# A change to a kernel

A Trainium2 kernel in raw Bass. Each change is traced through the code before it is run; then its result is given, and at the end why.

## The inputs

From the reference program:

~~~python
D_MODEL = 1024
BATCH = 1
SEQ = 512
DEPTH = 1
DEC_BATCH = 8
DEC_SEQ = 8
PAST_LEN = 2048
PAGE_SIZE = 128
HEAD_DIM = 64
D_ATTN = D_MODEL // 2
N_HEADS = D_ATTN // HEAD_DIM
N_KV_HEADS = N_HEADS // 4
GQA_GROUP = N_HEADS // N_KV_HEADS
KV_DIM = N_KV_HEADS * HEAD_DIM
N_BRANCH = 3
CMP_LEN = 32
CMP_STRIDE = 16
CMP_HIDDEN = HEAD_DIM
SEL_BLOCK = 64
N_SEL = 16
WINDOW = 512
ROT_DIM = HEAD_DIM // 4
ROPE_THETA = 500000.0
D_CONV = D_MODEL - D_ATTN
CONV_W = 3
D_MIX = D_ATTN + D_CONV
D_FF = ((8 * D_MODEL + 3 * 256 - 1) // (3 * 256)) * 256
N_IN = D_ATTN + 2 * N_BRANCH * KV_DIM + N_BRANCH * N_HEADS + 3 * D_CONV
Q_BLOCK = 64
EPS = 1e-6
NEG_INF = -1e30
SEL_BONUS = 1e3
kernel_name = 'hymba_nsa_shortconv_adaln_step'
~~~

The reference program's inputs, by name, type and shape:

~~~text
x_prompt: float32 [1, 512, 1024]
x_sample: float32 [8, 8, 1024]
cache_k_cmp: float32 [1, 160, 128, 2, 64]
cache_v_cmp: float32 [1, 160, 128, 2, 64]
cache_k_slc: float32 [1, 160, 128, 2, 64]
cache_v_slc: float32 [1, 160, 128, 2, 64]
state_k_win: float32 [1, 8, 512, 2, 64]
state_v_win: float32 [1, 8, 512, 2, 64]
state_conv: float32 [1, 8, 2, 512]
page_table: int32 [8, 16]
c_prompt: float32 [1, 1024]
c_sample: float32 [8, 1024]
w_ada: float32 [1, 1024, 6144]
b_ada: float32 [1, 6144]
ln1_g: float32 [1, 1024]
w_in: float32 [1, 1024, 2840]
q_norm_g: float32 [1, 64]
k_norm_g: float32 [1, 3, 64]
pe_cmp: float32 [1, 32, 64]
w_ck1: float32 [1, 2048, 64]
w_ck2: float32 [1, 64, 64]
w_cv1: float32 [1, 2048, 64]
w_cv2: float32 [1, 64, 64]
w_conv: float32 [1, 3, 512]
attn_out_g: float32 [1, 512]
conv_out_g: float32 [1, 512]
w_o: float32 [1, 1024, 1024]
ln2_g: float32 [1, 1024]
w_gu: float32 [1, 1024, 5632]
w_down: float32 [1, 2816, 1024]
~~~

## The kernel

This version passes the check below. Parts that the changes do not touch are left out, as marked.

~~~python
from contextlib import ExitStack
import concourse.bass as bass
import numpy as np
from concourse import mybir
ALU = mybir.AluOpType
ACT = mybir.ActivationFunctionType
AX = mybir.AxisListType.X
F32 = mybir.dt.float32
F32R = mybir.dt.float32r
I32 = mybir.dt.int32
U32 = mybir.dt.uint32
D = 1024
SEQ, NB, NQ = 512, 8, 8
TS = NB * NQ
TOK = SEQ + TS
HALF = TOK // 2
HD, NH, NKV, G = 64, 8, 2, 4
# ... lines 18 to 23 left out
NFT = NF // 128
NC1 = 30
NSEL_FREE = 13
LIFT, TIE = 2.0 ** 64, 1e-30
EPS = 1e-6
NEG = -1e30
QS = HD ** -0.5
WR = 4
CR = 4
TM = [128, 128, 128, 128, TS]
WIDE = TOK + TS
DN_ORDER = (4, 0, 1, 2, 3)
DN_KC = ((0, 1, 2, 3, 4, 5), (4, 3, 2, 1, 0, 5))
KEPT = NFT + 6
TQ, TKC, TVC, TKS, TVS, TKW, TVW, TG, TEND = 0, 512, 640, 768, 896, 1024, 1152, 1280, 1304
# ... lines 39 to 45 stand in the diff
HEADS_AT_ONCE = (4, 2, 1, 1)
STEPS = [(t, br, tuple(range(i, i + HEADS_AT_ONCE[t]))) for t in range(4) for br in range(2) for i in range(0, G, HEADS_AT_ONCE[t])]
NST = len(STEPS)
# ... lines 49 to 60 stand in the diff
CONV_SCALE, SAMPLE_OUT, SAMPLE_SQUARE, ADA_ROWS, MOD_TURN, MOD_COLS, GATES, ROOT = 8, 9, 13, 14, 17, 18, 17, 22
def constants():
    c = np.zeros((128, C_END), np.float32)
    p = np.arange(128)
    c[:, C_ID:C_ID + 128] = np.eye(128)
    inv = np.float32(500000.0) ** (-np.arange(8, dtype=np.float32) * np.float32(2.0) / np.float32(16))
    def cs(pos):
        ang = pos.astype(np.float32)[:, None] * inv[None, :]
        return np.concatenate([np.cos(ang), np.sin(ang)], 1)
    for t in range(5):
        c[:, C_ROPE + 16 * t:C_ROPE + 16 * t + 16] = cs(t * 128 + p if t < 4 else PAST + p % NQ)
    c[:, C_ROPEC:C_ROPEC + 16] = cs(p * 16 + 31)
    c[:, C_CAUS + 384:C_CAUS + 512] = np.where(p[None, :] <= p[:, None], 0, NEG)
# ... lines 74 to 80 left out
    for gp in range(4):
# ... lines 82 to 92 left out
def plan_banks():
    start, ring, wide, low_ring, extra = [], [], [], [], []
# ... lines 95 to 111 left out
    for n in range(3):
        for m in range(4):
            ring += [("cv", n, m, h) for h in range(2)]
            if n == 2:
                if m < 2:
                    ring += [("xt", 16 + m, i) for i in range(4)]
                if m in (1, 2):
                    ring.append(("pre", 15 + m))
                if m == 0:
                    ring += [("qT", g) for g in range(4)] + [("kct", 0)]
                if m == 1:
                    ring.append(("cS", 0))
                if m in (2, 3):
                    ring.append(("cmp", 14 + m))
                if m == 2:
                    ring.append(("cPT", 0))
                if m == 3:
                    ring.append(("imp", 0))
    ring += [("kct", 1), ("ulast",), ("kTn",)]
    pairs = len(ring)
    def turned(gp, c):
        return [("T", gp, c, b) for b in range(2)]
    ring += turned(0, 0) + [("yss", 0)] + turned(0, 1) + [("yss", 1)]
    wide += [("cO", 0)]
    for gp in range(4):
        more = gp < 3
        ring += [("S", gp, 0)] + turned(gp, 2) + [("S", gp, 1)]
        ring += [("cS", gp + 1)] * more
        ring += turned(gp, 3) + [("S", gp, 2)] + turned(gp, 4) + [("kct", 2)] * (gp == 0) + [("S", gp, 3)]
        ring += [("cPT", gp + 1)] * more
        ring += [("S", gp, 4), ("Sn", gp)]
# ... lines 143 to 154 stand in the diff
            low_ring += [("pcPT", CMP_TURN[s], hh) for hh in range(2)]
        if s in Q_TURN:
            low_ring.append(("qP", Q_TURN[s]))
        if LAG <= s < NST + LAG:
            low_ring += [("pPT", s - LAG, k) for k in range(2)]
        if s in CMP_SCORE:
            low_ring += [("pcS", CMP_SCORE[s], k) for k in range(2)]
        if s in OUT_SUM:
            low_ring.append(("ss", OUT_SUM[s]))
        if s == MOD_TURN:
            low_ring.append(("mod", 1))
    wide += [("pO", t) for t in range(4)]
    extra += [("ada", 2), ("ada", 1)]
    before = len(ring)
    ring += [("wo", 0, 0), ("wo", 0, 1), ("oT", 4), ("ss", 3)]
    ring += [("wo", 0, t) for t in range(2, 5)]
    for t in range(6):
        if t < 5:
            ring.append(("wo", 1, t))
        if t == 5:
            ring += [("gu", 0, x, 0) for x in range(2)]
        if t:
            ring += [("hT", t - 1, h) for h in range(2)]
    for i, h in GU_ORDER[1:]:
        ring += [("gu", i, x, h) for x in range(2)]
    ring += [("dn", n, t) for n in range(2) for t in DN_ORDER]
    at, used = {}, [0] * 8
    for keys, banks in ((start, (0, 1, 2, 3, 4, 5, 7)), ([("ada", 0)], (6,)), ([("cmp", 15)], (7,)),
                        ([("in", n, t) for n in range(3) for t in range(5)], range(8)),
                        (ring[:pairs], (0, 1, 2, 3, 4, 5)), (ring[pairs:before], (0, 1, 2, 3, 4)),
                        (low_ring, (0, 1, 2, 3, 4)), (extra, (5,)),
                        (ring[before:], (0, 1, 2, 3, 4, 5)), (wide, (6, 7))):
        for i, k in enumerate(keys):
# ... lines 188 to 200 left out
def decoder_kernel(nc, a, o):
    at = plan_banks()
    chunks = plan_weights()
    chunk_of = {k: i for i, (k, _) in enumerate(chunks)}
    with ExitStack() as ctx:
        place = {}
        def sb(name, cols, dt=F32, parts=128):
            place[name] = -(-nc.sbuf_base // 32) * 32
            return ctx.enter_context(nc.sbuf_tensor(name, [parts, cols], dt))
# ... lines 210 to 217 left out
        cst = sb("cst", C_END)
        hbuf = sb("hbuf", 8 * TOK)
        hT = hbuf[:, :].rearrange("p (k n) -> p k n", k=8)
        kTc = hbuf[:, 0:2048].rearrange("p (b s n) -> p b s n", b=2, s=2)
        pT = hbuf[:, 2048:4096].rearrange("p (s n) -> p s n", s=16)
        pTn = hbuf[0:TS, 4096:4352].rearrange("p (x n) -> p x n", x=2)
        ppT = [hbuf[:, c:c + 512].rearrange("p (k n) -> p k n", k=4) for c in (0, 512, 3072, 3584)]
        ppTc = hbuf[0:PNC, 1024:2048].rearrange("p (h n) -> p h n", h=8)
        proj = sb("proj", 5 * TEND)
        pj = proj[:, :].rearrange("p (t n) -> p t n", t=5)
        xs = proj[:, 0:5 * D].rearrange("p (t n) -> p t n", t=5)
        wring = sb("wring", WR * 2048)
        wch = wring[:, :].rearrange("p (r k n) -> p r k n", r=WR, k=4)
        arena = sb("arena", NFT * TOK)
# ... lines 232 to 235 left out
        late = arena[:, CR * 2048:NFT * TOK]
        hcT = late[:, 0:4 * TOK].rearrange("p (f n) -> p f n", f=4)
        ssb, wsb = late[:, 0:2112], late[:, 2112:2688]
        pTw = late[:, 2688:3200].rearrange("p (s n) -> p s n", s=4)
        x1t = late[:, 2688:3712].rearrange("p (s n) -> p s n", s=2)
        osm = late[0:TS, 0:1536].rearrange("p (h c n) -> p h c n", h=8, c=3)
        otmp, sqo = late[:, 1536:2048], late[:, 2048:2560]
        ulr = pj[TS:TS + 18, 4, 0:512]
        uvT = sb("uvT", 4 * TOK)
# ... lines 245 to 249 left out
        crow, scrow = hbuf[0:9, 2 * D:3 * D], hbuf[0:9, D:2 * D]
        ptf = hbuf[0:NB, 0:128]
        sgb = uvT[:, 0:2 * TOK].rearrange("p (s n) -> p s n", s=2)
        yt = uvT[:, 2 * TOK:2 * TOK + 1024].rearrange("p (s n) -> p s n", s=2)
        mem = sb("mem", 4 * TOK + 2048 + 7168)
        vTt = mem[:, 0:4 * TOK]
        vT = vTt.rearrange("p (f n) -> p f n", f=4)
        att = mem[:, 4 * TOK + 2048:]
        w1v = att[:, 0:2048].rearrange("p (x j r h) -> p x j r h", x=2, j=8, r=2)
        gbc = att[:, 5120:7168].rearrange("p (s n) -> p s n", s=2)
        rk1, yrs = att[:, 2048:2948], att[:, 4864:5440]
        kTn = att[:, 3584:3712].rearrange("p (x n) -> p x n", x=2)
        kcT = [att[:, c:c + 128] for c in (4096, 4224, 4352, 4480, 4608, 4736, 3712, 3840, 3968)]
        kcm = att[:, 4864:6016].rearrange("p (b n) -> p b n", b=9)
        vcm = att[:, 6016:7168].rearrange("p (b n) -> p b n", b=9)
        nrm_room = [(att[:, 4096:4608], att[:, 4608:4864]), (uvT[:, 2088:2216], uvT[:, 2216:2280])]
        xcmp = [z.rearrange("p (j k c) -> p j k c", j=8, k=2) for z in
                (uvT[:, 0:2048], vTt[:, 0:2048], uvT[:, 0:512], uvT[:, 512:1024])]
        arows = sb("arows", 1536)
# ... lines 269 to 277 stand in the diff
        cT = sb("cT", 256)
        stT = sb("stT", 64)
        modt = sb("modt", 288)
        mod = modt[:, :].rearrange("p (l x k b) -> p l x k b", l=2, x=2, k=8)
        gains = sb("gains", 256)
        ulast = sb("ulast", 72)
        gat = sb("gat", 120)
        gate = gat[:, :].rearrange("p (t h c) -> p t h c", t=5, h=8)
# ... lines 286 to 292 stand in the diff
        half = slv[:, 0:2 * NC].rearrange("p (k n) -> p k n", k=2)
        slu = slv[:, 256:256 + 2 * NC].rearrange("p (k n) -> p k n", k=2)
        orows = uvT[:, 0:4 * 192]
        orow = orows[:, :].rearrange("p (g c n) -> p g c n", g=4, c=3)
        pti = sb("pti", 16, I32, parts=NB)[:, :]
        idx = sb("idx", 8, U32)
        idh = sb("idh", 16, U32)
        pebt = sb("pebt", 2, parts=64)
        pct = sb("pct", 8 * PNC)
        pcp = pct[:, :].rearrange("p (h n) -> p h n", h=8)
        epst = sb("epst", 1)
        ident = cst[:, C_ID:C_ID + 128]
        ws = pairs_at("ws", mem, 0, 8192)[:, :].rearrange("p (s x n) -> p s x n", s=2, x=2)
        hhi = pairs_at("hhi", hbuf, 0, 8 * TOK)[:, :].rearrange("p (k n) -> p k n", k=8)
        ws1 = [[pairs_at(f"ws1_{i}_{x}", z, c0, 2048)[:, :] for x, (z, c0) in enumerate(places)]
               for i, places in enumerate((((arena, 4096), (arena, 6144)), ((mem, 4 * TOK + 4096), (arena, 0))))]
        h1hi = [z[:, WIDE * k:WIDE * k + WIDE] for n, z in
                [(n, pairs_at(f"h1hi_{i}", z, c0, n * WIDE)) for i, (n, z, c0) in enumerate(
# ... lines 311 to 317 left out
        dn_hi = [pairs_at(f"dn_hi{i}", z, c0, 4 * WIDE)[:, :].rearrange("p (k n) -> p k n", k=4)
                 for i, (z, c0) in enumerate(((hbuf, 0), (cst, C_ROPE)))]
        dn_lo = [[(k0, n, pairs_at(f"dn_lo{i}_{k0}", z, c0, n * SEQ)[:, :].rearrange("p (k n) -> p k n", k=n))
                  for k0, n, z, c0 in places]
                 for i, places in enumerate((((0, 4, hbuf, 4 * WIDE),), ((0, 2, mem, 8192), (2, 2, proj, 5 * D))))]
        first_hi = [pairs_at(f"first_hi{k}", z, c0, WIDE)[:, :].rearrange("p (k n) -> p k n", k=1)
                    for k, (z, c0) in enumerate(((arows, 0), (uvT, 2 * TOK)))] + [dn_hi[0][:, k:k + 1] for k in (2, 3)]
        first_lo = [pairs_at(f"first_lo{k}", z, c0, SEQ)[:, :].rearrange("p (k n) -> p k n", k=1)
                    for k, (z, c0) in enumerate(((arows, WIDE), (selb, 0)))] + [dn_lo[0][0][2][:, k:k + 1] for k in (2, 3)]
        in_tail, dn_tail = selb[0:TS, :], sgb[0:TS, 0, 0:512]
        qP = [z[:, t] for z in [pairs_at(f"qP{i}", tile, c0, 2048)[:, :].rearrange("p (t y g n) -> p t y g n", t=2, y=2, g=4)
                                for i, (tile, c0) in enumerate(((mem, 4 * TOK + 2048), (arena, 0)))] for t in range(2)]
        kP = [pairs_at(f"kP{y}", tile, c0, 1024)[:, :].rearrange("p (x n) -> p x n", x=2)
              for y, (tile, c0) in enumerate(((mem, 4 * TOK + 2048 + 2560), (arena, 4096)))]
        kcP = pairs_at("kcP", sb("kcP_room", 64), 0, 64)[:, :].rearrange("p (y n) -> p y n", y=2)
# ... lines 333 to 347 left out
        (cleared, scrow_ready, x_square, x_root, xn_ready, hT_ready, u_end_ready, y_ready, y_square, y_inv,
# ... lines 349 to 352 left out
         h1_hi, halves_ready, first_high, first_low, ada_read, kp_high, kp_low, qp_high, in_tail_ready, dn_tail_ready) = (sem(n) for n in (
# ... lines 354 to 357 left out
            "h1_hi halves_ready first_high first_low ada_read kp_high kp_low qp_high in_tail_ready dn_tail_ready").split())
        def ps(key):
            return bank[at[key][0]]
        def want_free(eng, key):
            b, n = at[key]
            if n:
                eng.wait_ge(bank_free[b], n)
        def want_filled(eng, key):
            b, n = at[key]
            eng.wait_ge(bank_filled[b], n + 1)
        def want_emptied(eng, key):
            b, n = at[key]
            eng.wait_ge(bank_free[b], n + 1)
        def fills(ins, key):
            ins.then_inc(bank_filled[at[key][0]], 1)
# ... lines 373 to 393 left out
        def high(copy, dst, src):
            return copy(dst, src)
# ... lines 396 to 453 left out
        def probs(s, k, j):
            w = 128 * (STEPS[s][0] + 1)
            return psb[(2 * s + k) % 8][:, w * j:w * j + w]
        def column(s, k, j):
            return 8 * (s % 4) + k * len(STEPS[s][2]) + j
        block = ctx.enter_context(nc.Block())
        @block.sync
        def _(sp):
# ... lines 462 to 464 left out
            def load(i):
# ... lines 466 to 506 left out
                if kind == "wo" and kh == 0:
                    for k in range(NKV):
# ... lines 509 to 584 left out
            for b in range(NB):
                sp.dma_start(late[NQ * b:NQ * b + NQ, 0:1536].rearrange("q (h n) -> q h n", h=8),
# ... lines 587 to 592 left out
            for n in range(2):
                for i, t in enumerate(DN_ORDER):
# ... lines 595 to 600 left out
        def _(pool):
# ... lines 602 to 620 left out
            for i, (name, b, last) in enumerate(caches):
                if i >= CR:
                    want_filled(pool, caches[i - CR][2])
                if i == 2:
                    hidden_load(0)
                    hidden_load(1)
                    for x, w in enumerate(("w_ck2", "w_cv2")):
# ... lines 628 to 667 left out
            for s in range(NST):
                t, br, gs = STEPS[s]
                pool.wait_ge(p_recip, s + 1)
                for k in range(NKV):
                    for j, g in enumerate(gs):
                        c, h, z = column(s, k, j), G * k + g, probs(s, k, j)
                        pool.tensor_scalar(z, z, pinv[:, c:c + 1], gate[:, t, h, 1 + br:2 + br], ALU.mult, ALU.mult).then_inc(p_scaled, 1)
                if s == GATES:
                    want_filled(pool, ("pS", GATES, 0))
# ... lines 677 to 691 left out
        def spread_chunks(copy, u, i, n):
            key = ("xt", u, i)
            for k in range(2):
                ins = copy(xcmp[u % 2 + (0 if u < 16 else 2)][64 * (i % 2):64 * (i % 2) + 64, 4 * (i // 2):4 * (i // 2) + 4, k, 0:n],
# ... lines 696 to 698 left out
        def _(act):
# ... lines 700 to 706 left out
            for name, n in (("ln1_g", 8), ("ln2_g", 8), ("attn_out_g", 4), ("conv_out_g", 4)):
                dst, src = rowb[r0:r0 + n, :], a[name].rearrange("l (k p) -> (l k) p", p=128)
                if name == "attn_out_g":
                    dst = dst.rearrange("g (k d) -> g k d", k=NKV)
                    src = a[name].rearrange("l (k g d) -> (l g) k d", k=NKV, g=G)
# ... lines 712 to 719 left out
            def spread(u):
                for i in (0, 2):
# ... lines 722 to 724 left out
                    spread_chunks(act.copy, u, i, CH if u < 16 else PCH)
            def second_chunks(u):
# ... lines 727 to 730 left out
                act.copy(half[:, :, 0:m], ps(("pre", u))[64:128, 0:2 * n].rearrange("p (k c) -> p k c", k=2)[:, :, 1:n]
# ... lines 732 to 738 left out
            def first_hidden(k):
                act.wait_ge(h1_mod, min(k + 1, 4))
                high(act.copy, h1hi[k][:, 0:TOK], hT[:, k]).then_inc(h1_hi, 1)
            def high_job1(j):
                if j >= 2:
                    job1_read(act, j - 2)
                for key, raw, hi, lo in job1_parts(j):
                    weights(act, key)
                    ins = high(act.copy, hi, raw)
# ... lines 748 to 753 left out
            def sample_tail(n):
# ... lines 755 to 758 left out
                act.copy(in_tail[:, 0:w], ps(("in", n, 4))[TS:2 * TS, 0:w]).then_inc(in_tail_ready, 1)
            spread(0)
            for u in range(16):
                if u < 15:
                    spread(u + 1)
                if 2 <= u <= 6:
# ... lines 765 to 768 left out
                    act.activation(hbuf[0:TM[t], 0:D], xs[0:TM[t], t, :], ACT.Square, accum_out=small[0:TM[t], t:t + 1]
# ... lines 770 to 780 left out
                for t in X_AT.get(u, ()):
                    want_filled(act, ("xT", t, 1))
                    frees(act.copy(hT[:, 4:8, 128 * t:128 * t + TM[t]],
# ... lines 784 to 798 left out
            for n in (0, 2):
# ... lines 800 to 805 left out
                for t in range(4):
# ... lines 807 to 811 left out
                    frees(act.copy(dst, src), ("in", n, t))
# ... lines 813 to 815 left out
            for m in range(4):
                if m == 2:
                    high_job1(8)
                for h in range(2):
                    want_filled(act, ("cv", 0, m, h))
                    frees(act.copy(hcT[:, m, HALF * h:HALF * h + HALF], ps(("cv", 0, m, h))[:, 0:HALF]), ("cv", 0, m, h))
            for j in range(9, 12):
                high_job1(j)
            def turned_blocks(i):
                want_filled(act, ("kct", i))
                nb, m = (4, NC) if i < 2 else (1, PNC)
                for b in range(4 * i, 4 * i + nb):
                    c0 = 128 * (b - 4 * i)
                    ins = act.copy(kcT[b][:, 0:m], ps(("kct", i))[:, c0:c0 + m])
# ... lines 830 to 833 left out
            def cmp_turned(gp):
# ... lines 835 to 837 left out
                frees(act.copy(ctb, ps(("cPT", gp))[0:NC, 0:128]), ("cPT", gp))
            def cmp_rows(gp):
                want_filled(act, ("cO", gp))
                for i in range(4):
                    r = slice(32 * i, 32 * i + 32)
                    ins = act.copy(orow[r, gp, 0, :], ps(("cO", gp))[r, 64 * (i % 2):64 * (i % 2) + 64])
# ... lines 844 to 858 left out
                    act.activation(gat[0:TS, 96:120], pj[0:TS, 4, TG:TEND], ACT.Exp, scale=-1.0).then_inc(gate_exp, 1)
                if m == 2:
                    second_chunks(17)
                    hidden(17)
                    cmp_turned(0)
            def key_part(gp, c):
                want_filled(act, ("T", gp, c, 0))
                if c >= 2:
                    want_filled(act, ("S", gp, c - 2))
                elif gp:
                    want_filled(act, ("S", gp - 1, c + 3))
                frees(act.copy(kTc[:, 0, c % 2, :], ps(("T", gp, c, 0))[:, :]), ("T", gp, c, 0))
# ... lines 871 to 876 stand in the diff
            frees(act.copy(ulr, ps(("ulast",))[0:18, :]), ("ulast",))
            for h in range(2):
                key_part(0, h)
                if h == 0:
                    nrm(2)
                want_filled(act, ("yss", h))
                frees(act.activation(yrs[:, HALF * h:HALF * h + HALF], ps(("yss", h))[:, 0:HALF], ACT.Sqrt,
                                     bias=epst[:, 0:1], scale=1.0 / 512), ("yss", h))
            for gp in range(4):
                more = gp < 3
                key_part(gp, 2)
                if more:
                    cmp_exp(gp + 1)
                key_part(gp, 3)
                key_part(gp, 4)
                if gp == 0:
                    turned_blocks(2)
                    want_emptied(act, ("kct", 2))
# ... lines 895 to 900 stand in the diff
                for i in (0, 2, 4):
                    want_filled(act, ("PT", gp, i))
                    dst = pTw if i == 4 else pT[:, 4 * i:4 * i + 4, :]
                    frees(act.copy(dst, ps(("PT", gp, i))[:, :].rearrange("p (s n) -> p s n", s=4)), ("PT", gp, i))
                if more:
# ... lines 906 to 918 stand in the diff
                act.activation(sqo, ps(("pO", t))[:, :], ACT.Square).then_inc(a_square, 1)
            for s in range(NST + LAG):
                if s < NST:
                    for k in range(NKV):
                        want_emptied(act, ("pS", s, k))
                        for j in range(len(STEPS[s][2])):
                            z, c = probs(s, k, j), column(s, k, j)
                            act.activation(z, z, ACT.Exp, bias=pmin[:, c:c + 1], scale=-1.0, accum_out=psum[:, c:c + 1]).then_inc(p_soft, 1)
                if s in CMP_TURN:
                    t = CMP_TURN[s]
                    for hh in range(2):
                        want_filled(act, ("pcPT", t, hh))
                        frees(act.copy(ppTc[:, 4 * hh:4 * hh + 4, :],
                                       ps(("pcPT", t, hh))[0:PNC, :].rearrange("p (h n) -> p h n", h=4)), ("pcPT", t, hh))
                if s in Q_TURN:
                    queries_high(Q_TURN[s])
                if s in OUT_COPY:
                    t = OUT_COPY[s]
                    want_filled(act, ("ss", t))
                    frees(act.copy(ssr[:, 128 * t:128 * t + 128], ps(("ss", t))[:, 0:128]), ("ss", t))
                if s >= LAG:
                    v = s - LAG
                    n = len(STEPS[v][2]) * (STEPS[v][0] + 1)
                    for k in range(NKV):
                        key = ("pPT", v, k)
                        want_filled(act, key)
                        frees(act.copy(ppT[(2 * v + k) % 4][:, 0:n, :], ps(key)[:, 0:128 * n].rearrange("p (k n) -> p k n", n=128)), key)
                if s in CMP_EXP:
                    cmp_prob(CMP_EXP[s])
# ... lines 948 to 959 left out
            def second_half(t):
# ... lines 961 to 967 left out
                for k0, n, z, _ in hlo_at[1:]:
                    ins = high(act.copy, hhi[:, k0:k0 + n, cols], z[:, :, cols])
                ins.then_inc(h_high, 1)
            def high_job(j):
# ... lines 972 to 974 left out
                for key, (raw, hi, lo) in zip(keys, job_parts(j)):
                    weights(act, key)
                    ins = high(act.copy, hi, raw)
# ... lines 978 to 980 left out
                elif j > NFT and j != KEPT:
# ... lines 982 to 987 left out
                    for raw, hi, lo in job_acts(j):
                        ins = high(act.copy, hi[:, :, 0:TOK], raw)
                    ins.then_inc(hi_ready, 1)
            def first_acts(k0, k1):
                for k in range(k0, k1):
# ... lines 993 to 995 left out
                    high(act.copy, hi[:, :, 0:TOK], raw).then_inc(first_high, 1)
            for t in range(6):
                if t < 5:
# ... lines 999 to 1001 left out
                    act.activation(late[0:TM[t], 0:D], xs[0:TM[t], t, :], ACT.Square, accum_out=small[0:TM[t], 16 + t:17 + t]
# ... lines 1003 to 1025 left out
            def down_tail(n):
# ... lines 1027 to 1029 left out
                act.copy(dn_tail, ps(("dn", n, 4))[TS:2 * TS, :]).then_inc(dn_tail_ready, 1)
# ... lines 1031 to 1037 left out
        def _(dve):
# ... lines 1039 to 1293 left out
            def cmp_select(gp):
                link(dve.tensor_reduce(sel32[:, 1:31], rk1.rearrange("p (j i) -> p j i", j=NC1), AX, ALU.add))
                link(dve.tensor_scalar(sel32[:, 1:31], sel32[:, 1:31], NSEL_FREE - 0.5, NEG, ALU.is_gt, ALU.mult))
                link(dve.tensor_copy(selb[:, 128 * gp:128 * gp + 128].rearrange("p (j c) -> p j c", j=32),
# ... lines 1298 to 1363 left out
            def scores(gp, c):
                key = ("S", gp, c)
                if c < 4:
                    m = selb[:, 128 * gp:128 * gp + 128].unsqueeze(1).to_broadcast([128, 4, 128])
# ... lines 1368 to 1372 left out
            def cmp_shifted(t):
                if t:
                    want_filled(dve, ("pcPT", t - 1, 1))
                mb = cst[:, C_CMB + PNC * t:C_CMB + PNC * (t + 1)].unsqueeze(1).to_broadcast([128, 4, PNC])
                for k in range(NKV):
                    key = ("pcS", t, k)
                    want_filled(dve, key)
                    frees(dve.tensor_tensor(pcp[:, 4 * k:4 * k + 4, :],
                                            ps(key)[:, 0:128].rearrange("p (h n) -> p h n", h=4)[:, :, 0:PNC], mb, ALU.add), key)
                    want_emptied(dve, key)
                link(dve.tensor_reduce(small[:, 160:168], pcp, AX, ALU.max))
                dve.tensor_tensor(pcp, pcp, small[:, 160:168].unsqueeze(2).to_broadcast([128, 8, PNC]), ALU.subtract
                                  ).then_inc(p_in, 1)
            def cmp_normed(t):
                dve.wait_ge(p_exp, t + 1)
                m01 = cst[:, C_CM01 + PNC * t:C_CM01 + PNC * (t + 1)].unsqueeze(1).to_broadcast([128, 8, PNC])
                link(dve.tensor_tensor(pcp, pcp, m01, ALU.mult))
                link(dve.tensor_reduce(small[:, 160:168], pcp, AX, ALU.add))
                link(dve.tensor_scalar(small[:, 160:168], small[:, 160:168], 1e-30, None, ALU.max))
                link(dve.reciprocal(small[:, 160:168], small[:, 160:168]))
                link(dve.tensor_tensor(small[:, 160:168], small[:, 160:168], gate[:, t, :, 0], ALU.mult))
                dve.tensor_tensor(pcp, pcp, small[:, 160:168].unsqueeze(2).to_broadcast([128, 8, PNC]), ALU.mult
                                  ).then_inc(p_prob, 1)
            def keys_low():
                dve.wait_ge(kp_high, 1)
                low(dve, kcP[:, 1, 0:PNC], kcT[8][:, 0:PNC], kcP[:, 0, 0:PNC]).then_inc(kp_low, 1)
                for x in range(2):
                    dve.wait_ge(kp_high, x + 2)
                    frees(low(dve, kP[1][:, x], ps(("kP", x))[:, :], kP[0][:, x]), ("kP", x))
            def queries_low(t):
                dve.wait_ge(qp_high, t + 1)
                frees(low(dve, qP[t][:, 1], ps(("qP", t))[:, :].rearrange("p (g n) -> p g n", g=4), qP[t][:, 0]), ("qP", t))
            def sample_heads(gp, x):
                key = ("O", gp, x)
                want_filled(dve, key)
                for i in range(4):
                    r = slice(32 * i, 32 * i + 32)
                    ins = dve.tensor_scalar(orow[r, gp, 1 + x, :], ps(key)[r, 64 * (i % 2):64 * (i % 2) + 64],
                                            small[r, 116 + x:117 + x], None, ALU.mult)
                frees(ins, key)
                if x:
                    want_emptied(dve, ("cO", gp))
                    want_emptied(dve, ("O", gp, 1))
                    dve.tensor_copy(small[:, 251:252], orow[:, gp, 2, 0:1]).then_inc(o_row, 1)
# ... lines 1417 to 1420 left out
            for gp in range(4):
                more = gp < 3
# ... lines 1423 to 1430 left out
                if more:
                    cmp_scores(gp + 1)
                key_part(gp, 3)
                if gp:
                    sample_heads(gp - 1, 0)
                scores(gp, 2)
                key_part(gp, 4)
                if more:
                    cmp_probs(gp + 1)
                if gp:
                    sample_heads(gp - 1, 1)
                scores(gp, 3)
                scores(gp, 4)
                nm = cst[:, C_NEW + 64 * gp:C_NEW + 64 * gp + 64]
                masked(("Sn", gp), ssb[:, 2048:2112], ps(("Sn", gp))[:, 0:64], nm, 4)
                frees(masked(("Sn", gp), wsb[:, 512:576], ps(("Sn", gp))[:, 64:128], nm, 6), ("Sn", gp))
# ... lines 1447 to 1453 stand in the diff
                    cmp_groups(gp + 1)
                    cmp_importance(gp + 1)
                    cmp_rank(gp + 1)
                for i in (1, 3, 5):
                    key = ("PT", gp, i)
                    if i == 5:
                        evac(key, pTn, ps(key)[0:TS, 0:256].rearrange("p (x n) -> p x n", x=2))
                    else:
                        evac(key, pT[:, 4 * i:4 * i + 4, :], ps(key)[:, :].rearrange("p (s n) -> p s n", s=4))
                    if i == 1 and more:
                        cmp_select(gp + 1)
# ... lines 1465 to 1479 stand in the diff
                dve.reciprocal(pinv[:, c], psum[:, c]).then_inc(p_recip, 1)
            def out_raw(t):
                key = ("pO", t)
                dve.wait_ge(a_square, t + 1)
                frees(dve.tensor_tensor(oT[:, :, 128 * t:128 * t + 128], ps(key)[:, :].rearrange("p (g n) -> p g n", g=G),
                                        colT[:, 16:20].unsqueeze(2).to_broadcast([128, G, 128]), ALU.mult), key)
            def sample_out():
                dve.wait_ge(rows_back, 128)
                ov = pj[0:TS, 4, 0:512].rearrange("p (h d) -> p h d", h=8)
                ot = otmp[0:TS, :].rearrange("p (h d) -> p h d", h=8)
                for x in range(3):
                    cf = gate[0:TS, 4, :, x:x + 1].to_broadcast([TS, 8, 64])
# ... lines 1492 to 1495 left out
                        dve.tensor_tensor(ov, ov, ot, ALU.add).then_inc(attn_ready, 1)
            for s in range(NST + 1):
                if s < NST:
                    t, _, gs = STEPS[s]
                    w = 128 * (t + 1)
                    for k in range(NKV):
                        key = ("pS", s, k)
                        want_filled(dve, key)
                        if s >= 4:
                            want_filled(dve, ("pPT", s - 4, k))
                        for j in range(len(gs)):
                            c = column(s, k, j)
# ... lines 1508 to 1515 stand in the diff
                    cmp_shifted(CMP_EXP[s])
                if s in CMP_NORM:
                    cmp_normed(CMP_NORM[s])
                if s == CONV_SCALE:
                    scale_conv()
                if s == SAMPLE_OUT:
                    sample_out()
                if s == ADA_ROWS:
                    ada_rows(1)
                if s == MOD_COLS:
                    mod_cols(1)
                if s in OUT_SUM:
# ... lines 1528 to 1531 left out
            dve.tensor_scalar(otmp[0:TS, :].rearrange("p (g k d) -> p g k d", g=G, k=NKV),
                              pj[0:TS, 4, 0:512].rearrange("p (k g d) -> p g k d", g=G, k=NKV), small[0:TS, 20:21], None, ALU.mult
# ... lines 1534 to 1555 left out
            def first_half(t):
# ... lines 1557 to 1563 left out
                link(high(dve.tensor_copy, hhi[:, 0:4, cols], z[:, :, cols]))
# ... lines 1565 to 1599 left out
            for h in range(2):
# ... lines 1601 to 1603 left out
                for k0, n, z, zl in dst:
# ... lines 1605 to 1615 left out
                    link(high(dve.tensor_copy, hhi[:, k0:k0 + n, SEQ:TOK], w))
# ... lines 1617 to 1655 left out
        def _(pe):
# ... lines 1657 to 1659 left out
            def products(dst, pairs, first, last):
                for k, ((sh, sl), (mh, ml)) in enumerate(pairs):
# ... lines 1662 to 1665 left out
            def products_tail(dst, pairs, first, last):
                for k, (s, (mh, ml)) in enumerate(pairs):
# ... lines 1668 to 1897 left out
            for x, c in enumerate((TKS, TKW)):
# ... lines 1899 to 1933 left out
                    want_free(pe, key)
                    pe.wait_ge(s_exp, 2 * gp + (1 if i < 4 else 2))
                    if i < 5:
                        src = wsb[:, 0:512] if i == 4 else ssb[:, 512 * i:512 * i + 512]
                        for s in range(4):
                            ins = turn(ps(key)[:, 128 * s:128 * s + 128], src[:, 128 * s:128 * s + 128])
                    else:
                        turn(ps(key)[0:TS, 0:128], ssb[:, 2048:2112])
                        ins = turn(ps(key)[0:TS, 128:256], wsb[:, 512:576])
                    fills(ins, key)
            def values(gp):
                for i in range(6):
# ... lines 1946 to 1952 stand in the diff
                        pe.wait_ge(win_loaded[1], 32 * (gp + 1))
                    if x:
                        vv = [wnd[:, 1, b, :].rearrange("p (s n) -> p s n", s=4) for b in range(2)]
                        pp, ns, vc = pTw, 4, TVW
                    else:
                        vv = [cache(pe, 18 + 4 * gp + b) for b in range(2)]
                        pp, ns, vc = pT, 16, TVS
                    for s in range(ns):
                        for b in range(2):
                            r = slice(64 * b, 64 * b + 64)
                            pe.matmul(ps(key)[r, 0:128], pp[:, s, r], vv[b][:, s, :], start=s == 0, stop=False)
                    for b in range(2):
# ... lines 1965 to 1969 left out
            def turn_prompt_keys():
                for x, c in enumerate((TKS, TKW)):
                    key = ("kP", x)
                    want_free(pe, key)
                    for t in range(4):
                        ins = turn(ps(key)[:, 128 * t:128 * t + 128], pj[:, t, c:c + 128])
                    fills(ins, key)
            def turn_prompt_queries(t):
                key = ("qP", t)
                want_free(pe, key)
                for g in range(G):
                    ins = turn(ps(key)[:, 128 * g:128 * g + 128], pj[:, t, 128 * g:128 * g + 128])
                fills(ins, key)
            def side_by_side(dst, t, g, keys):
                for y, (a_, b_) in enumerate(((0, 1), (1, 0), (0, 0))):
                    for k in range(NKV):
                        r = slice(64 * k, 64 * k + 64)
                        ins[k] = pe.matmul(dst[k], qP[t][r, a_, g, :], keys[b_][r], start=y == 0, stop=y == 2)
            ins = [None, None]
            def prompt_cmp_products(t):
                pe.wait_ge(kp_low, 1)
                want_emptied(pe, ("qP", t))
                for k in range(NKV):
                    want_free(pe, ("pcS", t, k))
                for g in range(G):
                    side_by_side([ps(("pcS", t, k))[:, 32 * g:32 * g + 32] for k in range(NKV)], t, g,
# ... lines 1996 to 2001 stand in the diff
                key = ("yss", h)
                want_free(pe, key)
                for m in range(4):
                    last = pe.matmul(ps(key)[:, 0:HALF], cst[:, C_ONE:C_ONE + 128], hcT[:, m, HALF * h:HALF * h + HALF],
                                     start=m == 0, stop=m == 3)
                fills(last, key)
            want_emptied(pe, ("kct", 1))
            want_emptied(pe, ("kTn",))
            for gp in range(4):
                more = gp < 3
                score(gp, 0)
                turn_keys(gp, 2)
                score(gp, 1)
                if more:
                    cmp_scores(gp + 1)
                turn_keys(gp, 3)
                score(gp, 2)
                turn_keys(gp, 4)
                if gp == 0:
                    turn_blocks(2)
                score(gp, 3)
                if more:
# ... lines 2024 to 2040 stand in the diff
                want_free(pe, key)
                pe.wait_ge(a_square, t + 1)
                for g in range(G):
# ... lines 2044 to 2062 stand in the diff
                    for hh in range(2):
                        key = ("pcPT", t, hh)
                        want_free(pe, key)
                        for j in range(4):
                            last = turn(ps(key)[0:PNC, 128 * j:128 * j + 128], pcp[:, 4 * hh + j, :])
                        fills(last, key)
                if s in CMP_VALUE:
                    t = CMP_VALUE[s]
                    key = ("pO", t)
                    want_free(pe, key)
                    for hh in range(2):
                        want_emptied(pe, ("pcPT", t, hh))
                    for g in range(G):
                        for k in range(NKV):
                            pe.matmul(ps(key)[64 * k:64 * k + 64, 128 * g:128 * g + 128], vcm[0:PNC, 8, 64 * k:64 * k + 64],
                                      ppTc[:, G * k + g, :], start=g == 0, stop=False)
                if s in Q_TURN:
                    turn_prompt_queries(Q_TURN[s])
                if LAG <= s < NST + LAG:
                    v = s - LAG
                    t, _, gs = STEPS[v]
                    for k in range(NKV):
                        key = ("pPT", v, k)
                        want_free(pe, key)
                        for j in range(len(gs)):
                            pe.wait_ge(p_scaled, SOFT[v] + len(gs) * k + j + 1)
# ... lines 2089 to 2092 left out
                if s > LAG:
                    v = s - LAG - 1
                    t, br, gs = STEPS[v]
                    for k in range(NKV):
                        want_emptied(pe, ("pPT", v, k))
                    for j, g in enumerate(gs):
                        for kk in range(t + 1):
                            for k in range(NKV):
                                c0 = (TVS, TVW)[br] + 64 * k
# ... lines 2102 to 2106 left out
                if s in CMP_SCORE:
                    prompt_cmp_products(CMP_SCORE[s])
                if s in OUT_SUM:
                    sum_squares(OUT_SUM[s])
                if s in ADA1_AT:
                    ada_step(1, ADA1_AT[s])
# ... lines 2113 to 2177 left out
            def down(n, t, j, ks, first, last):
# ... lines 2179 to 2181 left out
                if t == 4:
                    return products_tail(dst, [(acts[k][0][:, SEQ:WIDE], w[i]) for i, k in enumerate(ks)], first, last)
                return products(dst, [((acts[k][0][:, cols], acts[k][1][:, cols]), w[i]) for i, k in enumerate(ks)], first, last)
# ... lines 2185 to 2217 left out
_OUTS += [(f"p_{n}", (1, 1, SEQ, NKV, HD)) for n in ("k_cmp", "v_cmp", "k_slc", "v_slc", "k_win", "v_win")]
_OUTS += [("p_conv", (1, 1, 2, 512))]
_OUTS += [(f"s_{n}", (1, NB, NQ, NKV, HD)) for n in ("k_cmp", "v_cmp", "k_slc", "v_slc")]
_OUTS += [(f"s_{n}", (1, NB, SEQ, NKV, HD)) for n in ("k_win", "v_win")]
# ... lines 2222 to 2228 left out
    arrays, ins, outs = {}, {}, {}
# ... lines 2230 to 2233 left out
        ins[name] = nc.dram_tensor(f"in_{name}", x.shape, _mybir.dt.from_np(x.dtype), kind="ExternalInput").ap()
# ... lines 2235 to 2239 left out
~~~

## The check

Each version is built for the chip and then run in the instruction-level simulator with its race detector on. The run must end, and the outputs must be finite and agree with the reference within bounds. A version can fail by a data race, a semaphore race, a deadlock, NaN or inf, wrong values, a read of memory that it has not written, or a refusal by the build. The simulator fills memory that was never written with NaN and refuses most reads of bytes that still belong to an earlier tile.

## Change 1, to the kernel above

~~~diff
--- before.py
+++ after.py
@@ -39,7 +39,7 @@
 C_ID, C_P8, C_ROPE, C_ROPEC, C_CAUS, C_CMB, C_CM01, C_NEW, C_WIN, C_OVL, C_TRI, C_ONE, C_END = np.cumsum(
     [0, 128, 8, 80, 16, 512, 124, 124, 256, 512, 32, 900, 128]).tolist()
 ADA_AT = {4: 0, 5: 1, 6: 2, 7: 3, 8: 4, 9: 5, 10: 6, 11: 7}
-ADA1_AT = {1: 0, 3: 1, 5: 2, 6: 3, 8: 4, 9: 5, 11: 6, 13: 7}
+ADA1_AT = {2: 0, 3: 1, 5: 2, 6: 3, 8: 4, 9: 5, 11: 6, 13: 7}
 X_AT = {8: (0, 1), 9: (2, 3), 10: (4,)}
 GU_ORDER = [(0, 0), (1, 0), (0, 1), (1, 1)] + [(i, h) for i in range(2, NFT) for h in range(2)]
 ADA_COLS = [(0, 2048), (3 * D, 2048), (2 * D, 1024), (5 * D, 1024)]
@@ -49,12 +49,12 @@
 FIRST = [[s for s in range(NST) if STEPS[s][0] == t][0] for t in range(4)] + [NST]
 SOFT = [sum(NKV * len(x[2]) for x in STEPS[:s]) for s in range(NST + 1)]
 LAG = 3
-Q_TURN = {0: 1, 2: 2, 8: 3}
-CMP_SCORE = {1: 1, 4: 2, 10: 3}
-CMP_EXP = {2: 1, 5: 2, 11: 3}
-CMP_NORM = {3: 1, 6: 2, 12: 3}
-CMP_TURN = {1: 0, 4: 1, 7: 2, 14: 3}
-CMP_VALUE = {3: 0, 5: 1, 9: 2, 16: 3}
+Q_TURN = {0: 1, 2: 2, 9: 3}
+CMP_SCORE = {2: 1, 5: 2, 10: 3}
+CMP_EXP = {3: 1, 6: 2, 11: 3}
+CMP_NORM = {4: 1, 7: 2, 12: 3}
+CMP_TURN = {2: 0, 5: 1, 8: 2, 14: 3}
+CMP_VALUE = {3: 0, 6: 1, 9: 2, 16: 3}
 OUT_SQUARE = {6: 0, 10: 1, 18: 2}
 OUT_SUM = {7: 0, 11: 1, 19: 2}
 OUT_COPY = {8: 0, 12: 1, 20: 2}
@@ -143,12 +143,15 @@
         if more:
             ring.append(("imp", gp + 1))
             wide.append(("cO", gp + 1))
+        else:
+            ring += [("kP", x) for x in range(2)] + [("qP", 0)] + [("pcS", 0, k) for k in range(2)]
         ring += [("PT", gp, i) for i in range(6)]
+        if not more:
+            ring += [("pS", 0, k) for k in range(2)] + [("qP", 1)] + [("pS", 1, k) for k in range(2)]
         if more:
             ring += turned(gp + 1, 0) + turned(gp + 1, 1)
         wide += [("O", gp, 0), ("O", gp, 1)]
-    low_ring += [("kP", x) for x in range(2)] + [("qP", 0)] + [("pcS", 0, k) for k in range(2)]
-    for s in range(NST + LAG + 1):
+    for s in range(2, NST + LAG + 1):
         if s < NST:
             low_ring += [("pS", s, k) for k in range(2)]
         if s in CMP_TURN:
@@ -269,9 +272,10 @@
         stc = arows[0:16, 512:1024]
         rowb = sb("rowb", 128, parts=52)
         winb = mem[:, 4 * TOK:4 * TOK + 2048]
+        selb = sb("selb", 512)
         wnd = winb.rearrange("p (x b n) -> p x b n", x=2, b=2)
-        psb = [late[:, 2688:3200], late[:, 3200:3712], hbuf[:, 2048:2560], hbuf[:, 2560:3072], hbuf[:, 4096:4608]]
-        psb += [winb[:, 512 * i:512 * i + 512] for i in range(3)]
+        psb = [winb[:, 0:512], winb[:, 512:1024], late[:, 3200:3712], selb[:, :], hbuf[:, 2048:2560], hbuf[:, 2560:3072],
+               hbuf[:, 4096:4608], winb[:, 1024:1536]]
         ssr = late[:, 3712:4224]
         w2 = sb("w2", 128, parts=64)
         colT = sb("colT", 52)
@@ -286,7 +290,6 @@
         small = sb("small", 256)
         psum, pinv, pmin = small[:, 128:160], small[:, 176:208], small[:, 208:240]
         hss, hrt = sb("hss", NORM_COL[-1]), sb("hrt", NORM_COL[-1])
-        selb = sb("selb", 512)
         sel32 = sb("sel32", 32)
         imps = sb("imps", NC1)
         slv = late[0:64, 2304:2816]
@@ -871,6 +874,13 @@
             def cmp_prob(t):
                 act.wait_ge(p_in, t + 1)
                 act.activation(pct[:, :], pct[:, :], ACT.Exp, scale=QS).then_inc(p_exp, 1)
+            def queries_high(t):
+                want_filled(act, ("qP", t))
+                high(act.copy, qP[t][:, 0], ps(("qP", t))[:, :].rearrange("p (g n) -> p g n", g=4)).then_inc(qp_high, 1)
+            def prompt_keys_high():
+                for x in range(2):
+                    want_filled(act, ("kP", x))
+                    high(act.copy, kP[0][:, x], ps(("kP", x))[:, :]).then_inc(kp_high, 1)
             cmp_rows(0)
             turned_blocks(1)
             want_filled(act, ("ulast",))
@@ -895,6 +905,9 @@
                     high(act.copy, kcP[:, 0, 0:PNC], kcT[8][:, 0:PNC]).then_inc(kp_high, 1)
                 if more:
                     cmp_turned(gp + 1)
+                else:
+                    prompt_keys_high()
+                    queries_high(0)
                 act.wait_ge(s_min, gp + 1)
                 act.activation(ssb, ssb, ACT.Exp, bias=small[:, 112:113], scale=-1.0, accum_out=small[:, 114:115]).then_inc(s_exp, 1)
                 act.activation(wsb, wsb, ACT.Exp, bias=small[:, 113:114], scale=-1.0, accum_out=small[:, 115:116]).then_inc(s_exp, 1)
@@ -906,13 +919,6 @@
                     key_part(gp + 1, 0)
                     key_part(gp + 1, 1)
                     cmp_rows(gp + 1)
-            def queries_high(t):
-                want_filled(act, ("qP", t))
-                high(act.copy, qP[t][:, 0], ps(("qP", t))[:, :].rearrange("p (g n) -> p g n", g=4)).then_inc(qp_high, 1)
-            for x in range(2):
-                want_filled(act, ("kP", x))
-                high(act.copy, kP[0][:, x], ps(("kP", x))[:, :]).then_inc(kp_high, 1)
-            queries_high(0)
             cmp_prob(0)
             def out_square(t):
                 want_filled(act, ("pO", t))
@@ -1447,7 +1453,10 @@
                 want_emptied(dve, ("Sn", gp))
                 dve.tensor_reduce(small[:, 112:113], small[:, 104:109], AX, ALU.min)
                 dve.tensor_reduce(small[:, 113:114], small[:, 109:111], AX, ALU.min).then_inc(s_min, 1)
-                if gp == 3:
+                if not more:
+                    keys_low()
+                    queries_low(0)
+                    cmp_shifted(0)
                     dve.wait_ge(bias_loaded, 64)
                     ada_rows(2)
                 if more:
@@ -1465,15 +1474,8 @@
                 if more:
                     key_part(gp + 1, 0)
                     key_part(gp + 1, 1)
-                else:
-                    keys_low()
-                    queries_low(0)
-                    cmp_shifted(0)
                 dve.wait_ge(s_exp, 2 * gp + 2)
                 link(dve.reciprocal(small[:, 116:118], small[:, 114:116]))
-            for x in range(2):
-                sample_heads(3, x)
-            cmp_normed(0)
             def inverse_sums(s):
                 dve.wait_ge(p_soft, SOFT[s + 1])
                 c = slice(column(s, 0, 0), column(s, 0, 0) + NKV * len(STEPS[s][2]))
@@ -1508,8 +1510,13 @@
                             ins = dve.tensor_tensor_reduce(probs(s, k, j), ps(key)[:, w * j:w * j + w], cst[:, C_CAUS + 512 - w:C_CAUS + 512],
                                                            -QS, 3e38, ALU.add, ALU.min, pmin[:, c:c + 1])
                         frees(ins, key)
+                if s == 0:
+                    cmp_normed(0)
                 if s:
                     inverse_sums(s - 1)
+                if s == 1:
+                    for x in range(2):
+                        sample_heads(3, x)
                 if s in Q_TURN:
                     queries_low(Q_TURN[s])
                 if s in CMP_EXP:
@@ -1946,7 +1953,7 @@
                     want_emptied(pe, ("PT", gp, i))
                 for x in range(2):
                     if gp == 3 and x:
-                        prompt_cmp_products(0)
+                        prompt_scores(1)
                     key = ("O", gp, x)
                     want_free(pe, key)
                     if x:
@@ -1996,6 +2003,19 @@
                                  [kcP[:, y, :] for y in range(2)])
                 for k in range(NKV):
                     fills(ins[k], ("pcS", t, k))
+            def prompt_scores(s):
+                t, br, gs = STEPS[s]
+                w = 128 * (t + 1)
+                want_emptied(pe, ("qP", t))
+                if t == 0:
+                    want_emptied(pe, ("kP", br))
+                for k in range(NKV):
+                    want_free(pe, ("pS", s, k))
+                for j, g in enumerate(gs):
+                    side_by_side([ps(("pS", s, k))[:, w * j:w * j + w] for k in range(NKV)], t, g,
+                                 [kP[y][:, br, 0:w] for y in range(2)])
+                for k in range(NKV):
+                    fills(ins[k], ("pS", s, k))
             for h in range(2):
                 turn_keys(0, h)
                 pe.wait_ge(y_square, 4)
@@ -2024,17 +2044,22 @@
                     cmp_turn(gp + 1)
                 score(gp, 4)
                 score_new(gp)
+                if not more:
+                    turn_prompt_keys()
+                    turn_prompt_queries(0)
                 ada_step(2, 2 * gp)
                 if more:
                     cmp_values(gp + 1)
                 ada_step(2, 2 * gp + 1)
+                if not more:
+                    prompt_cmp_products(0)
                 turn_probs(gp)
                 if more:
                     turn_keys(gp + 1, 0)
                     turn_keys(gp + 1, 1)
                 else:
-                    turn_prompt_keys()
-                    turn_prompt_queries(0)
+                    prompt_scores(0)
+                    turn_prompt_queries(1)
                 values(gp)
             def sum_squares(t):
                 key = ("ss", t)
@@ -2044,19 +2069,9 @@
                     last = pe.matmul(ps(key)[:, 0:128], cst[:, C_ONE:C_ONE + 128], sqo[:, 128 * g:128 * g + 128],
                                      start=g == 0, stop=g == G - 1)
                 fills(last, key)
-            for s in range(NST + LAG + 1):
-                if s < NST:
-                    t, br, gs = STEPS[s]
-                    w = 128 * (t + 1)
-                    if t == 0:
-                        want_emptied(pe, ("kP", br))
-                    for k in range(NKV):
-                        want_free(pe, ("pS", s, k))
-                    for j, g in enumerate(gs):
-                        side_by_side([ps(("pS", s, k))[:, w * j:w * j + w] for k in range(NKV)], t, g,
-                                     [kP[y][:, br, 0:w] for y in range(2)])
-                    for k in range(NKV):
-                        fills(ins[k], ("pS", s, k))
+            for s in range(2, NST + LAG + 1):
+                if 2 <= s < NST:
+                    prompt_scores(s)
                 if s in CMP_TURN:
                     t = CMP_TURN[s]
                     pe.wait_ge(p_prob, t + 1)
~~~

### Trace

1. Hunks in order.
- `ADA1_AT` moves its first step from s=1 to s=2.
- `Q_TURN` moves query block 3 from s=8 to s=9, and the five `CMP_*` tables move by up to one step.
- `plan_banks` puts kP, qP 0, pcS 0, pS 0, qP 1 and pS 1 in the gp=3 part of `ring`. `low_ring` starts at s=2.
- `selb` is allocated earlier, and `psb` gets new homes.
- ACT runs the high copies of kP and qP 0 inside gp=3.
- DVE runs `keys_low`, `queries_low(0)` and `cmp_shifted(0)` before the PT copies, `cmp_normed(0)` at s=0 and `sample_heads(3, x)` at s=1.
- PE gets `prompt_scores`, calls it for s=0 and s=1 around `values(3)`, and starts its loop at 2.

2. Does any table entry fall at a PE step that no longer exists? The PE loop is now `range(2, NST + LAG + 1)`. `Q_TURN` key 0 is served by the explicit `turn_prompt_queries(1)`. `CMP_TURN`, `CMP_SCORE` and `ADA1_AT` start at 2, and `CMP_VALUE` at 3. ACT and DVE still loop from 0, so they meet `Q_TURN[0]`. No entry is lost.

3. Does PE fill banks in planned order? At gp=3 PE does S4, Sn, kP0, kP1, qP0, pcS0 (both k), PT0..5, pS0, qP1, then pS1 inside `values(3)`. The plan appends exactly that. `ada` is in bank 5 and O in banks 6 and 7. In the loop the order is pS, pcPT, qP, pPT, pcS, ss, as in `low_ring`.

4. Does the join of the two rings fit? From `pairs`: 6 initial entries, 26 for gp=0 (with kct 2), 25 each for gp=1 and 2, 28 for gp=3. That totals 110, a multiple of 5, so pS(2,0) takes bank 0 directly after pS(1,1) took bank 4. Its predecessor there is pS(0,0). The per-bank counts remain in PE order.

5. Could gp=3 deadlock? Five entries back, kP0 waits for a T(3,4) half, qP0 for S3, pcS0 for S4, pcS1 for Sn.
- DVE frees Sn and increments `s_min` before `keys_low`.
- ACT does `prompt_keys_high` and `queries_high(0)` before waiting for `s_min`; these need only PE fills, which need no exponent.
- `kp_high` reaches 1 at gp=0 and 2, 3 here, matching `kp_high, 1` and `x + 2`. `qp_high` reaches 1.
- PE then passes `kp_low` and `want_emptied(qP 0)` and fills pcS0, so DVE passes `cmp_shifted(0)`.
- `ada_rows(2)` follows both bank-5 steps on PE.
- ACT's exponent releases `turn_probs(3)`; PT0 and PT1 need the kP banks, PT2 needs qP0, PT3 and PT4 need pcS0. All are already freed. PT5 needs PT0, which ACT frees.

6. Could the middle join deadlock? pS(0,0) waits for PT1, pS(0,1) for PT2, qP1 for PT3, pS(1,0) for PT4, pS(1,1) for PT5. ACT and DVE free these without needing `values(3)`. DVE at s=0 needs pS0, then `p_exp` 1, then `qp_high` 2. ACT gives the first in `cmp_prob(0)` and the second at its s=0 after its exponents. At s=1 DVE frees pS1 before `sample_heads(3, x)`, which needs both O banks; PE fills them without waiting on a later DVE step.

7. Steps 2 to 4: pS2 needs pS0. pcPT(0,0) needs qP1, pcPT(0,1) needs pS(1,0), qP2 needs pS(1,1). pcS(1) needs pS2, freed by DVE at s=2. pS3 needs pcPT0, freed by ACT at s=2. pPT(0,0) needs qP2. pPT(0,1) needs pcS(1,0), freed by DVE at s=3 in `cmp_shifted(1)`. ACT calls `cmp_prob(1)` at s=3 after copying pPT(0), and DVE waits for it only at s=4. There is no ring of waits.

8. Middle and late trips: at s=5 pPT(2,1) needs pS(5,0), and pcS(2,1) needs pcPT(1,0), copied by ACT at s=5. At s=6 pPT(3,1) needs pcS(2,0), freed at DVE s=6. At s=8 pPT(5,0) needs ss 0, copied by ACT at s=8. At s=9 pPT(6,0) needs pPT(5,0). qP3 is low by DVE s=9, before `CMP_SCORE` 10 and the first t=3 step, 14. At s=21 the schedule is unchanged.

9. The order of accumulation in pO: t=1 steps are 2 to 5, and v=2 is summed at s=6, where `CMP_VALUE` 1 runs earlier in the same trip with `start=g == 0`. For t=2, 9 precedes 10. For t=0, 3 precedes 4. pO(0) shares its wide bank with O(3,0), freed at DVE s=1. `ppTc` for t=1 is written at ACT s=5, after the t=0 read at PE s=3, and t=2 at s=8, after s=6.

10. New `psb` homes, slot (2s+k)%8.
- s=0: `winb[:, 0:1024]`, the key window, whose last PE turn was in `turn_keys(3, 4)`, before pS0 is filled.
- s=1: `late[:, 3200:3712]` and `selb`. `pTw` ends at 3200, so the x=1 values still being read are untouched. `scores(3, c)` on DVE was the last reader of `selb`.
- s=2: `hbuf[:, 2048:3072]`, part of `pT`. DVE waits for pS2, which PE issues after `values(3)`; matmuls complete in order.
- s=3: `pTn` and a value-window part, also after `values(3)`.
- Reuse is held by `want_filled(dve, ("pPT", s - 4, k))`.

11. Does `selb` clash at the end? `first_lo` places a tile there, but it is written in the output stage, after PE turned the last scores. `in_tail` belongs to the input projection. Moving the allocation leaves the total unchanged, and `selb` exists before `psb` and `pairs_at` use it.

12. Are the earlier kP writes safe? `kP[0]` is att 2560 to 3584 and overlaps `rk1` (2048 to 2948). Its last reader is `cmp_select(3)` in DVE gp=2, before the PT(2,3) copy that `values(2)` awaits, so kP at gp=3 is later. `kP[1]` at arena 4096 lies where the cache ring seems to be; the slot mapping is left out. The old version also wrote it with no wait on `values(3)`, and the new time is still after every `turn_keys(3, c)`, so only key reads need ordering there, and they have it.

13. Delayed `sample_heads(3, x)`: `small[:, 116:118]` is computed at the end of gp=3, and columns 128 to 240 are what s=0 touches. The reciprocal is linked. Pool or SP waiting for `o_row` is left out, but DVE reaches that increment without any `p_scaled` increment from Pool.
`small[:, 160:168]` and `pcp` are held by `cmp_shifted(0)` and later used by `cmp_normed(0)`; the body of `ada_rows` between them is left out.

14. No fault was found. The riskiest new access is DVE's s=1 write to `late[:, 3200:3712]` and `selb` while PE still reads `pTw`; it closes by `pTw = late[:, 2688:3200]`. The s=2 write into `pT` closes by `want_filled(dve, key)` on pS2. What remains is unseen lines about the window buffers and the cache slots. The forecast is a pass.

Verdict before the run: it passes the check (chance of passing: 83 in 100).

### Result

The version passed the check. It also gave the right result on a Trainium2 chip.

## Why change 1 passed

A near version deadlocked:

~~~text
DeadlockException: Deadlock detected!
simulate(): machine quiescent with 39 timeline(s) still parked — deadlock:
  core 0 I-1366: parked on SemWait { wait: SyncWait { sync_type: semaphore, id: 101, ant_name: Some("bank_filled1"), wait_mode: sem_ge_imm, wait_value: Some(56), wait_reg: None }, receive_overhead_ns: 8 }
  core 0 I-241: parked on SemWait { wait: SyncWait { sync_type: semaphore, id: 212, ant_name: Some("ada_read"), wait_mode: sem_ge_imm, wait_value: Some(19), wait_reg: None }, receive_overhead_ns: 0 }
[cut]
~~~

From that version to this one:

~~~diff
--- before.py
+++ after.py
@@ -50,5 +50,5 @@
 SOFT = [sum(NKV * len(x[2]) for x in STEPS[:s]) for s in range(NST + 1)]
 LAG = 3
-Q_TURN = {0: 1, 2: 2, 8: 3}
+Q_TURN = {0: 1, 2: 2, 9: 3}
 CMP_SCORE = {2: 1, 5: 2, 10: 3}
 CMP_EXP = {3: 1, 6: 2, 11: 3}
~~~

The rule comes from the code: `want_free` makes PE wait until a bank's previous holder is freed, and the low ring turns over five banks. The near version breaks at `qP` 3.

Counting `low_ring` from `pS(2,0)` as 0, `ss` 0 is entry 31. With `Q_TURN` at 9, `qP` 3 is entry 40 and follows entry 35, `pcPT(2,1)`, which ACT copies out at s=8. Entry 36, `pPT(5,0)`, inherits the bank of `ss` 0. ACT runs `OUT_COPY` 0 at s=8 before it waits for that `pPT`, so PE proceeds.

The near version has `8: 3`. There `qP` 3 is entry 36 and follows `ss` 0. ACT at s=8 runs `queries_high(Q_TURN[s])` before the `OUT_COPY` block. It waits for `qP` 3 to be filled, while PE waits for `ss` 0 to be freed by an ACT copy further down the same queue.

The message shows I-1366 parked on `bank_filled1`. Entries 31 and 36 both lie in bank 1, so this is likely ACT's wait in `queries_high(3)`; the message names neither engine nor key. I-241, parked on `ada_read`, is likely a consequence. The line that prevents the cycle is `Q_TURN = {0: 1, 2: 2, 9: 3}`.

The trace in hindsight. Step 8 decided it: it states that `pPT(5,0)` needs `ss` 0, "copied by ACT at s=8", which recounts as entry 36 after 31. It left implicit the order within ACT's s=8 trip, and never named the predecessor of `qP` 3, entry 35. Step 14 picked the `psb` write as riskiest, although the near version broke on the bank ring.

The ring count of 6 + 26 + 50 + 28 = 110 holds.

Steps 12 and 13 rested on left-out lines (cache slots, `ada_rows`), and step 10 on the left-out body of `turn_keys`, which reads the key window; the split itself is printed in `wnd = winb.rearrange("p (x b n) -> p x b n", x=2, b=2)`, and `values` reads the half with x=1. The result settles these for the simulator; the chip run shows a right result there too.

To carry over. When a step table feeding a shared bank ring is shifted, recount each moved entry's predecessor and check that the engine waiting for the new fill does not free that predecessor only later in its own queue.
